# A change to a kernel

A Trainium2 kernel in raw Bass. Each change is traced through the code before it is run; then its result is given, and at the end why.

## The inputs

From the reference program:

~~~python
D_MODEL = 1024
BATCH = 1
SEQ = 512
DEPTH = 1
GRID_W = 64
CTX_LEN = 256
HY_WIDTH = 512
ML_HEADS = 4
ML_DK = 64
ML_DV = 128
ML_WIDTH = ML_HEADS * ML_DV
MIX_WIDTH = HY_WIDTH + ML_WIDTH
HY_COLS = 3 * HY_WIDTH
QK_COLS = ML_HEADS * ML_DK
N_GATES = 4 * ML_HEADS
ML_COLS = 2 * QK_COLS + 2 * ML_WIDTH + N_GATES
IN_COLS = HY_COLS + ML_COLS
SHORT_W = 3
FILTER_EMB = 33
FILTER_HIDDEN = 64
DECAY_TARGET = 1e-2
FAST_DECAY_PCT = 0.3
SLOW_DECAY_PCT = 1.5
CHUNK = 128
GATE_CAP = 15.0
N_EXPERTS = 16
EXPERT_FF = 2048
CAP_FACTOR = 2
EPS = 1e-6
kernel_name = 'hyena_mlstm_ec_moe_diffusion_block'
_drawn_inputs = setup_inputs
def setup_inputs(seed: int = 0) -> dict:
    key = jax.random.key(seed)
    ks = iter(jax.random.split(key, 40))
    def nrm(shape, scale):
        return scale * jax.random.normal(next(ks), shape, jnp.float32)
    D, E, F, H = D_MODEL, N_EXPERTS, EXPERT_FF, ML_HEADS
    f_bias = jnp.linspace(3.0, 6.0, H, dtype=jnp.float32)[None, :]
    ml_gate_b = jnp.concatenate([nrm((DEPTH, H), 0.1), f_bias + nrm((DEPTH, H), 0.1),
                                 nrm((DEPTH, H), 0.1), f_bias + nrm((DEPTH, H), 0.1)], axis=-1)
    return {
        'x': nrm((BATCH, SEQ, D), 1.0),
        'c': nrm((BATCH, D), 1.0),
        'ctx': nrm((BATCH, CTX_LEN, D), 1.0),
        'c_ctx': nrm((D,), 1.0),
        'w_mod': nrm((DEPTH, D, 6 * D), D ** -0.5),
        'b_mod': nrm((DEPTH, 6 * D), 0.01),
        'pre_norm1': 1.0 + nrm((DEPTH, D), 0.05),
        'post_norm1': 1.0 + nrm((DEPTH, D), 0.05),
        'pre_norm2': 1.0 + nrm((DEPTH, D), 0.05),
        'post_norm2': 1.0 + nrm((DEPTH, D), 0.05),
        'w_in': nrm((DEPTH, D, IN_COLS), D ** -0.5),
        'conv_w': nrm((DEPTH, SHORT_W, HY_COLS), SHORT_W ** -0.5),
        'conv_b': nrm((DEPTH, HY_COLS), 0.01),
        'filt_w1': nrm((DEPTH, FILTER_EMB, FILTER_HIDDEN), FILTER_EMB ** -0.5),
        'filt_b1': nrm((DEPTH, FILTER_HIDDEN), 0.1),
        'filt_w2': nrm((DEPTH, FILTER_HIDDEN, FILTER_HIDDEN), FILTER_HIDDEN ** -0.5),
        'filt_b2': nrm((DEPTH, FILTER_HIDDEN), 0.1),
        'filt_w3': nrm((DEPTH, FILTER_HIDDEN, FILTER_HIDDEN), FILTER_HIDDEN ** -0.5),
        'filt_b3': nrm((DEPTH, FILTER_HIDDEN), 0.1),
        'filt_w4': nrm((DEPTH, FILTER_HIDDEN, 2 * HY_WIDTH), 0.02),
        'filt_freq': 1.0 + nrm((DEPTH, FILTER_HIDDEN), 0.05),
        'hyena_bias': nrm((DEPTH, HY_WIDTH), 0.5),
        'ml_gate_b': ml_gate_b,
        'ml_norm': 1.0 + nrm((DEPTH, ML_WIDTH), 0.05),
        'w_out': nrm((DEPTH, MIX_WIDTH, D), MIX_WIDTH ** -0.5),
        'w_router': nrm((DEPTH, D, E), D ** -0.5),
        'w_exp_gate': nrm((DEPTH, E, D, F), D ** -0.5),
        'w_exp_up': nrm((DEPTH, E, D, F), D ** -0.5),
        'w_exp_down': nrm((DEPTH, E, F, D), F ** -0.5),
    }
def setup_inputs(seed=0):
    import zlib
    import numpy as np
    out = dict(_drawn_inputs(seed))
    spreads = {}
    factors = {'post_norm2': 2.71}
    for name, (base, spread) in spreads.items():
        noise = np.random.default_rng([zlib.crc32(name.encode()), seed]).standard_normal(out[name].shape)
        drawn = base * np.exp(spread * noise) if base else spread * noise
        out[name] = jnp.asarray(drawn.astype(out[name].dtype))
    for name, factor in factors.items():
        out[name] = (out[name] * factor).astype(out[name].dtype)
    return out
~~~

## The kernel

This version passes the check below. Parts that the changes do not touch are left out, as marked.

~~~python
import math
from contextlib import ExitStack
import numpy as np
import concourse.bass as bass
from concourse import mybir
F32 = mybir.dt.float32
ALU = mybir.AluOpType
ACT = mybir.ActivationFunctionType
AX = mybir.AxisListType
D, L, LC = 1024, 512, 256
P = 128
KD = D // P
NLT, NCT = L // P, LC // P
NTT = NLT + NCT
HY, DK, DV, NH = 512, 64, 128, 4
QK = NH * DK
GRID_W = 64
E, FF, CAP = 16, 2048, 64
# ... lines 19 to 23 left out
NSLOT, SLOTF = 8, 4096
CH = 512
# ... lines 26 to 33 left out
C_ID, C_UP, C_LO, C_ONE, C_BF, C_BB, C_IO, C_TC = 0, 128, 256, 384, 512, 640, 768, 832
C_COLS = 836
def shape_constants():
    i = np.arange(P)
    cst = np.zeros((P, C_COLS), np.float32)
    cst[:, C_ID:C_ID + P] = np.eye(P)
    cst[:, C_UP:C_UP + P] = i[:, None] <= i[None, :]
    cst[:, C_LO:C_LO + P] = i[:, None] >= i[None, :]
# ... lines 42 to 48 stand in the diff
    quarter = D // 4
    omega = 1.0 / (10000.0 ** (np.arange(quarter, dtype=np.float64) / quarter))
    def emb(n):
        ang = np.arange(n, dtype=np.float64)[:, None] * omega[None, :]
        return np.concatenate([np.sin(ang), np.cos(ang)], axis=-1)
    rows = L // GRID_W
    er, ec = emb(rows), emb(GRID_W)
    pe = np.concatenate([np.broadcast_to(er[:, None, :], (rows, GRID_W, D // 2)),
                         np.broadcast_to(ec[None, :, :], (rows, GRID_W, D // 2))], axis=-1)
    pe = np.ascontiguousarray(pe.reshape(L, D).astype(np.float32))
    w = 2.0 * np.pi * np.arange(L) / L
    f = np.linspace(1e-4, BANDS - 1, BANDS)
    ang = w[:, None] * f[None, :]
    zf = np.concatenate([tpos[:, None].astype(np.float64), np.cos(ang), -np.sin(ang)], axis=-1)
    zft = np.ascontiguousarray(zf[even_odd].T.astype(np.float32))
    lo, hi = math.log(1e-2) / 1.5, math.log(1e-2) / 0.3
    deltas = np.abs(np.linspace(lo, hi, HY, dtype=np.float32))
    dl = np.ascontiguousarray(np.broadcast_to(deltas[None, :], (P, HY)).astype(np.float32))
    a = (np.pi / L) * (even_odd[:, None].astype(np.float64) * (np.arange(L // 2)[None, :] + 0.5))
# ... lines 68 to 73 left out
    return {"cst": cst, "pos": pe, "zft": zft, "dl": dl, "dft": tiles(fwd), "idft": tiles(inv)}
# ... lines 75 to 80 left out
def block_kernel(nc, A, out):
    ctx = ExitStack()
    with ctx:
# ... lines 84 to 88 left out
        def slot(n, a=0, b=SLOTF):
            return ring[:, n * SLOTF + a:n * SLOTF + b]
        xl = sb("xl", NLT * D)
        yacc = sb("yacc", NLT * D)
        moe = sb("moe", 6144)
        fr = sb("fr", 3584)
        g2p = sb("g2p", D)
        cst = sb("cst_sb", C_COLS)
        col = sb("col", 620)
        ident = cst[:, C_ID:C_ID + P]
        ones = cst[:, C_ONE:C_ONE + P]
        x3 = xl[:, :].rearrange("p (c n) -> p c n", c=NLT)
# ... lines 101 to 103 left out
        aff2 = col[:, 168:184].rearrange("p (w k) -> p w k", w=2)
        sst = col[:, 184:190]
        std = col[:, 190:196]
        rst = col[:, 196:202]
        epsc = col[:, 202:203]
        fqt = col[0:FH, 203:204]
        slotm = col[:, 204:268].rearrange("p (e c) -> p e c", e=E)
# ... lines 111 to 113 left out
        rs2 = col[:, 340:344]
# ... lines 115 to 120 left out
        sy = col[:, 576:580]
        sdy = col[:, 580:584]
        ry = col[:, 584:588]
# ... lines 124 to 127 left out
        g1p = slot(2, 3072, 4096)
# ... lines 129 to 175 left out
        us = fr[:, 0:2048].rearrange("p (c n) -> p c n", c=NLT)
        ymt = fr[:, 0:2048].rearrange("p (h t) -> p h t", h=NH)
        ctmp = fr[:, 2048:3072].rearrange("p (b n) -> p b n", b=2)
        tot = fr[:, 2048:2048 + 516].rearrange("p (b c n) -> p b c n", b=2, c=2)
        dab = fr[:, 2570:2578].rearrange("p (b c) -> p b c", b=4)
        ssq = fr[:, 2580:2596]
        mrow = fr[:, 3072:3584]
        gt = moe[:, 3584:4352]
        xst = moe[:, 0:1024].rearrange("p (k n) -> p k n", k=KD)
        sil = moe[:, 1024:2048].rearrange("p (b n) -> p b n", b=2)
        hid = moe[:, 2048:3072].rearrange("p (b n) -> p b n", b=2)
        hdt = moe[:, 3072:4096].rearrange("p (b n) -> p b n", b=2)
        ye = moe[:, 4096:5120]
        psel = moe[:, 5120:5632].rearrange("p (c n) -> p c n", c=NLT)
        pw = fr[:, 2048:2560].rearrange("p (c n) -> p c n", c=NLT)
        pwt = moe[:, 5632:6144].rearrange("p (c n) -> p c n", c=NLT)
        peq = fr[:, 0:512].rearrange("p (c n) -> p c n", c=NLT)
        y3 = yacc[:, :].rearrange("p (c n) -> p c n", c=NLT)
# ... lines 194 to 211 stand in the diff
        d_w = [sem(f"d_w{i}") for i in range(2)]
        d_ring = [sem(f"d_ring{i}") for i in range(NSLOT)]
        d_extra = sem("d_extra")
        d_out = sem("d_out")
# ... lines 216 to 226 stand in the diff
                 "a_pwt", "a_ye", "a_hdt", "a_fsd", "g_ms", "g_zero", "g_kw", "g_sel", "g_cp"]
        S = {n: sem(n) for n in names}
        SLOT_OF = [3, 7, 6, 5, 0, 1, 4, 2]
        NPAIR = E // 2
        TILES = []
        for e2 in range(2):
            for q in range(4):
                TILES += [("g", 4 * e2 + q), ("u", 4 * e2 + q)]
# ... lines 235 to 239 left out
        DONE = [("m", 0), ("m", 1), ("m", 2), ("m", 3), ("m", 4), ("i", 0), ("m", 5), ("i", 1), ("m", 6),
                ("i", 2), ("m", 7), ("i", 3), ("m", 8), ("i", 4), ("m", 9), ("m", 10), ("m", 11), ("i", 5),
                ("o", 0), ("o", 1)]
        def done_count(kind, i):
            return DONE.index((kind, i)) + 1
# ... lines 245 to 257 left out
        def _(sp):
            def rows(dst, r, src, n):
                sp.dma_start(dst[r:r + n, :], src.rearrange("(a b) -> a b", b=P)).then_inc(d_vec2, 16)
            sp.dma_start(cst[:, :], A["cst"]).then_inc(d_cst, 16)
            sp.dma_start(dlb, A["dl"]).then_inc(d_cst, 16)
            sp.wait_ge(S["g_ms"], 1)
# ... lines 264 to 267 left out
            sp.dma_start(fw3[0:FH, :], A["filt_w3"][0]).then_inc(d_taps, 16)
            sp.dma_start(fw4[0:FH, :], A["filt_w4"][0]).then_inc(d_taps, 16)
            sp.dma_start(hyb[0:1, :], A["hyena_bias"]).then_inc(d_taps, 16)
            sp.dma_start(slot(5, 0, 2048), A["dft"]).then_inc(d_dft, 16)
            def weight(n):
                kind, i, at = LOADS[n]
                before = [t[0:2] for t in LOADS[:n] if t[2] == at]
                if before:
                    sp.wait_ge(S["p_w"], done_count(*before[-1]))
# ... lines 277 to 285 left out
                sp.dma_start(dst, src.rearrange("(k p) n -> p k n", p=P)).then_inc(d_w[at], 16)
            for n in range(len(LOADS)):
                if n == 2:
                    sp.dma_start(cx, A["ctx"][0].rearrange("(c p) n -> p c n", p=P)).then_inc(d_ctx, 16)
                    sp.dma_start(x3, A["x"][0].rearrange("(c p) n -> p c n", p=P)).then_inc(d_x, 16)
                    sp.dma_start(xn, A["pos"].rearrange("(c p) n -> p c n", p=P)).then_inc(d_pos, 16)
                if n == 4:
                    sp.dma_start(wgate_sb, w_in[:, 6 * CH:6 * CH + 16].rearrange("(k p) n -> p k n", p=P))\
                        .then_inc(d_gate, 16)
                    sp.dma_start(gb, A["ml_gate_b"][0].partition_broadcast(P)).then_inc(d_gate, 16)
                if n == 6:
                    sp.wait_ge(S["p_htl"], KD)
                    sp.dma_start(slot(6, 1808, 3856), A["idft"]).then_inc(d_inv, 16)
                weight(n)
            def expert_tile(i, pair):
# ... lines 301 to 315 left out
                sp.dma_start(dst, src).then_inc(loaded, 16)
            def used(i, pair):
                kind, st = TILES[i]
                sp.wait_ge(S["p_dn" if kind == "d" else "p_gu"], 8 * pair + st + 1)
            sp.wait_ge(S["p_w"], done_count("i", 5))
            expert_tile(0, 0)
            sp.wait_ge(S["p_inv"], NCH)
            expert_tile(1, 0)
            sp.wait_ge(S["p_num"], 16)
            expert_tile(2, 0)
            expert_tile(3, 0)
            sp.wait_ge(S["v_grow"], 2)
            sp.dma_start(wr.rearrange("p (a b) e -> p a (b e)", b=2), A["w_router"][0].rearrange("(a p b) e -> p a (b e)", p=P, b=2)).then_inc(d_wr, 16)
# ... lines 329 to 335 stand in the diff
            expert_tile(NSLOT, 0)
            for i in range(1, NTI):
                if i != NSLOT:
                    used(i, 0)
                expert_tile((i + NSLOT) % NTI, 0 if i + NSLOT < NTI else 1)
            with sp.Fori(1, NPAIR - 1) as j:
                for i in range(NTI):
                    used(i, j)
# ... lines 344 to 347 left out
            for c in (1, 2, 0, 3):
                if c:
                    sp.wait_ge(S["v_res"], c)
                else:
                    sp.wait_ge(S["g_y0"], 2)
                sp.dma_start(out[0, c * P:(c + 1) * P, :], y3[:, c, :]).then_inc(d_out, 16)
            sp.wait_ge(d_out, 16 * NLT)
        @block.gpsimd
        def _(pool):
# ... lines 357 to 360 left out
            g.memset(moe[:, 5632:5888], 0.0).then_inc(S["g_zero"], 1)
            g.memset(epsc, EPS).then_inc(S["g_zero"], 1)
# ... lines 363 to 368 left out
            for i, (o, norm) in enumerate(((2 * D, "post_norm1"), (5 * D, "post_norm2"))):
                r = 64 * i
                pool.dma_start(brow[r:r + 33:32, :], A["b_mod"][0, o:o + D].rearrange("(a n) -> a n", a=2)).then_inc(d_row, 16)
# ... lines 372 to 385 left out
            def combination(j, first):
# ... lines 387 to 391 left out
                if not first:
                    pool.wait_ge(S["p_pwt"], j)
# ... lines 394 to 397 left out
            pool.wait_ge(S["v_slot"], 2)
            combination(0, True)
            pool.wait_ge(S["p_dn"], 1)
# ... lines 401 to 403 left out
            pool.wait_ge(S["a_y0"], 1)
            g.tensor_tensor(y3[:, 0, :], y3[:, 0, :], g2p[:, :], ALU.mult).then_inc(S["g_y0"], 1)
            pool.wait_ge(S["g_y0"], 1)
            g.tensor_tensor(y3[:, 0, :], y3[:, 0, :], x3[:, 0, :], ALU.add).then_inc(S["g_y0"], 1)
        @block.tensor
        def _(pe):
            mm, tr = nc.tensor.matmul, nc.tensor.transpose
            idn = ident
            users = {}
            def take(b):
                if b in users:
                    pe.wait_ge(*users[b])
            def upper(m):
                return ident[0:m, 0:m]
            pe.wait_ge(d_cst, 32)
            pe.wait_ge(d_vec2, 16 * N_VEC2)
            tr(B[1][:, 0:R2_ROWS], vr2[0:R2_ROWS, :], upper(R2_ROWS)).then_inc(S["p_vt"], 1)
            for n, w in enumerate((fw1[0:FEMB, :], fw2[0:FH, :], fw3[0:FH, :])):
# ... lines 422 to 425 left out
                for half in range(2):
                    if n:
                        pe.wait_ge(S["a_fil"], 2 * n + half - 1)
                    src = fh[0:FH, half * LC:(half + 1) * LC] if n else zft[0:FEMB, half * LC:(half + 1) * LC]
                    mm(B[2 + half][0:FH, (n % 2) * LC:(n % 2 + 1) * LC], w, src, start=True, stop=True).then_inc(S["p_fil"], 1)
                if n == 0:
# ... lines 432 to 434 left out
                    tr(B[0][:, 140:152], vr3[0:12, 1:2 * P:2], upper(12)).then_inc(S["p_vt"], 1)
# ... lines 436 to 451 left out
            def mod_tile(i):
# ... lines 453 to 460 left out
                x.then_inc(S["p_w"], 1)
# ... lines 462 to 469 left out
            def gate_rows(g, n0, b0):
                pe.wait_ge(S["v_grow"], g + 1)
                for h in range(2):
                    take(b0 + h)
                    row = 32 * (n0 + h)
                    mm(B[b0 + h][:, :], ident[:, row:row + 1].to_broadcast([P, P]), mrow[:, :],
                       start=True, stop=True).then_inc(S["p_g1"], 1)
# ... lines 477 to 528 left out
            def hyena_tile(i):
                w = weights("i", i).rearrange("p (k n) -> p k n", k=KD)
                for m in range(NCH):
# ... lines 532 to 534 left out
                    x.then_inc(S["p_hy" if m < NCH - 1 else "p_w"], 1)
# ... lines 536 to 555 left out
            mm(B[0][:, 96:120], ones, lf[:, 1, :, :], start=True, stop=True).then_inc(S["p_cs"], 1)
# ... lines 557 to 559 left out
            tr(B[1][0:64, 0:P], aco, idn).then_inc(S["p_at"], 1)
# ... lines 561 to 569 left out
            for m in range(4):
# ... lines 571 to 576 left out
                if m == 0:
                    pe.wait_ge(S["v_m"], 1)
                    take(1)
                    tr(B[1][0:64, 0:P], mcur, idn).then_inc(S["p_mt"], 1)
# ... lines 581 to 583 left out
            for c in range(NCT):
# ... lines 585 to 587 left out
                x.then_inc(S["p_kc"] if c < NCT - 1 else S["p_w"], 1)
# ... lines 589 to 608 left out
            for t in range(NTT):
# ... lines 610 to 612 left out
                x.then_inc(S["p_v"] if t < NTT - 1 else S["p_w"], 1)
# ... lines 614 to 666 left out
            for c in range(NLT):
# ... lines 668 to 670 left out
                x.then_inc(S["p_o"] if c < NLT - 1 else S["p_w"], 1)
# ... lines 672 to 724 left out
            def project(c, ks, halves=(0, 1)):
                for half in halves:
# ... lines 727 to 732 left out
                    if ks[-1] == KD - 1:
                        x.then_inc(S["p_w" if c == NLT - 1 else "p_y"], 1)
                        users[b] = (S["v_x1"], b + 1)
# ... lines 736 to 740 left out
            for i in range(NLT):
                pe.wait_ge(S["v_hn"], i + 1)
                b = 6 + i % 2
                take(b)
                for h in range(NH):
                    x = tr(B[b][:, h * P:(h + 1) * P], hsum[:, i, h * P:(h + 1) * P], idn)
                x.then_inc(S["p_ytr"], 1)
                users[b] = (S["a_yt"], i + 1)
            mod_turn(2, 6)
            pe.wait_ge(S["a_yt"], NLT)
            project(0, ml_ks)
            gate_rows(1, 2, 6)
# ... lines 753 to 773 stand in the diff
            rows_turned(1)
            project(3, range(KD), (0,))
# ... lines 776 to 809 stand in the diff
                for k in range(4):
                    for c in range(NLT):
                        dk = 4 * g + k
                        x = mm(B[6 + g][:, k * P:(k + 1) * P], x3[:, c, pair_rows(dk)], psel[:, c, :],
                               start=(c == 0), stop=(c == NLT - 1))
                x.then_inc(S["p_xs"], 1)
            def expert_pair(jm, first, last):
                def ring_tile(kind, st):
                    i = TILES.index((kind, st))
                    if first and i == NSLOT:
# ... lines 820 to 822 left out
                    if i % NSLOT == 0 and not (first and i == 0):
                        count = count - 1
                    pe.wait_ge(d_ring[i % NSLOT], 16 * count)
                    return slot(SLOT_OF[i % NSLOT])
                def gate_up(e2):
                    for q in range(4):
                        wg = ring_tile("g", 4 * e2 + q).rearrange("p (k n) -> p k n", k=2)
                        wu = ring_tile("u", 4 * e2 + q).rearrange("p (k n) -> p k n", k=2)
                        if e2 == 0 and q == 0:
                            pe.wait_ge(S["v_xs"], 4 * jm + 8)
# ... lines 833 to 842 left out
                        x.then_inc(S["p_gu"], 1)
                def turn(e2, m):
                    pe.wait_ge(S["v_hid"], 8 * jm + 8 + 4 * e2 + 2 * m + 2)
# ... lines 846 to 848 left out
                    x.then_inc(S["p_ht"], 1)
                def down(e2):
                    turned = S["v_hdt" if e2 else "a_hdt"]
                    for q in range(4):
# ... lines 853 to 864 left out
                        x.then_inc(S["p_dn"], 1)
# ... lines 866 to 878 left out
                x.then_inc(S["p_pwt"], 1)
# ... lines 880 to 890 left out
            def scatter(jm, ns):
                for n in ns:
                    c, half = divmod(n, 2)
# ... lines 894 to 898 left out
                    mm(B[6 + half][:, :], pwt[:, c, :], ye[:, half * CH:(half + 1) * CH],
                       start=True, stop=True).then_inc(S["p_sca"], 1)
# ... lines 901 to 909 left out
        def _(act):
# ... lines 911 to 918 left out
            def link(ins):
                done[0] += 1
                ins.then_inc(S["a_ch"], 1)
                act.wait_ge(S["a_ch"], done[0])
            act.wait_ge(d_cst, 32)
            for c in range(NLT):
                a.activation(dcy[:, c, :], dlb, ACT.Exp, scale=cst[:, C_TC + c:C_TC + c + 1]).then_inc(S["a_dec"], 1)
            for n in range(6):
# ... lines 927 to 930 left out
                a.activation(fh[0:FH, h], fa[0:FH, h], ACT.Sin, scale=TURN).then_inc(S["a_fil"], 1)
            act.wait_ge(S["v_vt"], 2)
            a.activation(mcur[:, 0:16], v1t[:, R_C:R_C + 16], ACT.Tanh, scale=0.5).then_inc(S["a_th"], 1)
            def odd_part(n, p_done, dst, banks, used):
                act.wait_ge(p_done, 2 * n + 1)
                a.activation(dst, B[banks[n][0]][:, :], ACT.Copy).then_inc(used, 1)
            def filter_odd(n):
                odd_part(n, S["p_ksp"], ksp[:, n % 2, n // 2, 1, :], ksp_bank, S["a_ksp"])
            def squares(t):
# ... lines 940 to 944 left out
                a.activation(sq, src, ACT.Square, accum_out=sst[:, t:t + 1]).then_inc(S["a_ss"], 1)
# ... lines 946 to 955 left out
            a.activation(std, sst, ACT.Sqrt, scale=1.0 / D, bias=epsc).then_inc(S["a_std"], 1)
# ... lines 957 to 959 left out
            for k in range(KD):
                act.wait_ge(S["p_htl"], k + 1)
                a.activation(ht[:, k, LC:], B[htl_bank[k]][:, :], ACT.Identity, scale=aff1[:, 0, 0, k:k + 1],
                             bias=aff1[:, 0, 1, k:k + 1]).then_inc(S["a_htl"], 1)
            act.wait_ge(S["p_gt"], 1)
            a.activation(gt[0:16, LC:], B[0][0:16, :], ACT.Copy).then_inc(S["a_gt"], 1)
            a.activation(gt[0:16, 0:LC], B[0][32:48, 0:LC], ACT.Copy).then_inc(S["a_gt"], 1)
# ... lines 967 to 969 left out
            a.activation(lf, lf, ACT.Ln, bias=1.0).then_inc(S["a_lf"], 1)
# ... lines 971 to 977 left out
            for i in range(NCH):
                act.wait_ge(S["p_utr"], i + 1)
                a.activation(us[:, :, i * P:(i + 1) * P], B[i % 2][:, :].rearrange("p (c n) -> p c n", c=NLT),
                             ACT.Copy).then_inc(S["a_us"], 1)
            for g in range(2):
                act.wait_ge(S["p_ktr"], g + 1)
                a.activation(kk[:, NCT + 2 * g:NCT + 2 * g + 2, :],
                             B[g][:, :].rearrange("p (c n) -> p c n", c=2), ACT.Copy).then_inc(S["a_ktr"], 1)
            for t in range(NTT):
                if t < NTT - 1:
                    act.wait_ge(S["p_v"], t + 1)
                else:
                    act.wait_ge(S["p_w"], done_count("i", 4))
                a.activation(v1[:, t, :, 0:DV], B[v_bank[t]][:, :].rearrange("p (h n) -> p h n", h=NH),
                             ACT.Copy).then_inc(S["a_v"], 1)
# ... lines 993 to 997 left out
            def carried(h):
                for n in range(4 * h, 4 * h + 4):
# ... lines 1000 to 1003 left out
                    for c in (2 * cp, 2 * cp + 1):
                        o = (c % 2) * (DV + 1)
                        r = 32 * d + 4 * step_of(d, NCT + c) + h
                        a.activation(tot[:, n % 2, c % 2, :], B[5 + 2 * (n % 2)][:, o:o + DV + 1], ACT.Copy,
                                     scale=ew[:, 0, r:r + 1]).then_inc(S["a_n2"], 1)
            def head_squares(h):
# ... lines 1010 to 1012 left out
                for c in range(NLT):
                    a.activation(usq[:, c, :], hsum[:, c, h * DV:(h + 1) * DV], ACT.Square,
                                 accum_out=ssq[:, NH * c + h:NH * c + h + 1]).then_inc(S["a_hq"], 1)
# ... lines 1016 to 1020 left out
            for c in range(NLT):
                if c < NLT - 1:
                    act.wait_ge(S["p_o"], c + 1)
                else:
                    act.wait_ge(S["p_w"], done_count("i", 5))
                a.activation(og[:, c, :], B[o_bank[c]][:, :], ACT.Tanh, scale=0.5).then_inc(S["a_o"], 1)
# ... lines 1027 to 1031 left out
                head_squares(h)
                if h + 2 < NH:
                    decays(h + 2)
            act.wait_ge(S["a_hq"], NLT * NH)
            a.activation(ssq, ssq, ACT.Sqrt, scale=1.0 / DV, bias=epsc).then_inc(S["a_sq"], 1)
            for c in range(NLT):
                act.wait_ge(S["p_ytr"], c + 1)
                for h in range(NH):
# ... lines 1040 to 1048 stand in the diff
                    if c < NLT - 1:
# ... lines 1050 to 1070 stand in the diff
                    a.activation(xst[:, 4 + k, :], B[7][:, k * P:(k + 1) * P], ACT.Identity,
                                 scale=aff2[:, 0, 4 + k:5 + k], bias=aff2[:, 1, 4 + k:5 + k]).then_inc(S["a_xs"], 1)
            def expert_pair(j, last):
                def silu(e2):
                    act.wait_ge(S["p_gu"], 8 * j + 4 * e2 + 4)
                    for n in range(4):
                        o, i = (slice(CAP, P), slice(0, CAP)) if n % 2 == 0 else (slice(0, CAP), slice(CAP, P))
                        a.activation(sil[o, n // 2, :], B[n][i, :], ACT.Silu).then_inc(S["a_sil"], 1)
                def results(e2):
                    act.wait_ge(S["p_dn"], 8 * j + 4 * e2 + 4)
                    for half in range(2):
                        a.activation(ye[CAP * e2:CAP * (e2 + 1), half * CH:(half + 1) * CH],
                                     B[5][CAP * half:CAP * (half + 1), :], ACT.Copy).then_inc(S["a_ye"], 1)
                silu(0)
                for m in range(2):
                    act.wait_ge(S["p_ht"], 4 * j + m + 1)
                    a.activation(hdt[:, m, :], B[3 if m else 4][:, :], ACT.Copy).then_inc(S["a_hdt"], 1)
                results(0)
                silu(1)
                act.wait_ge(S["p_pwt"], j + 1)
                a.activation(pwt, B[4][:, :].rearrange("p (c n) -> p c n", c=NLT), ACT.Copy).then_inc(S["a_pwt"], 1)
# ... lines 1092 to 1098 left out
            for c in range(NLT):
                act.wait_ge(S["v_yacc"], 8 * (NPAIR - 1) + 2 * c + 2)
                link(a.activation(xst[:, :, :].rearrange("p k n -> p (k n)"), y3[:, c, :], ACT.Square,
                                  accum_out=ss2[:, c:c + 1]))
                a.activation(sd2[:, c:c + 1], ss2[:, c:c + 1], ACT.Sqrt, scale=1.0 / D, bias=epsc).then_inc(S["a_fsd"], 1)
            act.wait_ge(S["v_ry"], 1)
            a.activation(y3[:, 0, :], y3[:, 0, :], ACT.Copy, scale=ry[:, 0:1]).then_inc(S["a_y0"], 1)
        @block.vector
        def _(dve):
            v = nc.vector
            done = [0]
            def link(ins):
                done[0] += 1
                ins.then_inc(S["v_ch"], 1)
                dve.wait_ge(S["v_ch"], done[0])
            def stt(out_, in0, sc, in1, op0, op1):
                return v.scalar_tensor_tensor(out=out_, in0=in0, scalar=sc, in1=in1, op0=op0, op1=op1)
            dve.wait_ge(d_taps, 48)
            v.tensor_tensor(fws[0:FH, 0, :], fw4[0:FH, 0:HY], fw4[0:FH, HY:2 * HY], ALU.add).then_inc(S["v_fws"], 1)
# ... lines 1118 to 1122 left out
            for n in range(6):
# ... lines 1124 to 1131 left out
                if n == 1:
                    dve.wait_ge(S["p_vt"], 2)
                    link(v.tensor_copy(v1t, B[0][:, 0:R1_ROWS]))
                    halves = B[0][:, 128:152].rearrange("p (b n) -> p n b", b=2)
# ... lines 1136 to 1139 left out
            for n, (w, c) in enumerate(TAPS):
                dve.wait_ge(S["p_kf"], n + 1)
                v.tensor_tensor(hpm[:, w, c, :], B[4 + n % 4][:, :], dcy[:, c, :], ALU.mult).then_inc(S["v_kf"], 1)
                if n == 1:
# ... lines 1144 to 1146 left out
                    stt(z, z, 0.5, hyb[0:1, :], ALU.mult, ALU.add).then_inc(S["v_hpm"], 1)
# ... lines 1148 to 1154 left out
            for c in range(NLT):
                v.tensor_tensor(x3[:, c, :], x3[:, c, :], xn[:, c, :], ALU.add).then_inc(S["v_x"], 1)
# ... lines 1157 to 1173 left out
            def mod_rows(r):
                if r < 3:
                    dve.wait_ge(S["p_w"], done_count("m", 4 * r + 3))
                    if r:
                        dve.wait_ge(S["p_modt"], r)
                    if r == 2:
                        dve.wait_ge(S["p_g1"], 2)
# ... lines 1181 to 1194 left out
            for k in range(KD):
                dve.wait_ge(S["p_htc"], k + 1)
                v.tensor_scalar(ht[:, k, 0:LC], B[htc_bank[k]][:, 0:LC], aff1[:, 1, 0, k:k + 1],
                                aff1[:, 1, 1, k:k + 1], ALU.mult, ALU.add).then_inc(S["v_htc"], 1)
# ... lines 1199 to 1205 left out
            def conv(n):
# ... lines 1207 to 1209 left out
                else:
                    dve.wait_ge(S["p_w"], done_count("i", i))
# ... lines 1212 to 1226 left out
            for d in range(2):
                o = d * NTT * 16
                src = B[1][:, o:o + NTT * 16].rearrange("p (s n) -> p s n", s=NTT)[:, :, 8 * d:8 * d + 8]
                bias = gb[:, 8 * d:8 * d + 8].unsqueeze(1).broadcast_to([P, NTT, 8])
                v.tensor_tensor(th[:, d, :, :], src, bias, ALU.add).then_inc(S["v_gsum"], 1)
# ... lines 1232 to 1276 left out
            for c in range(NCT):
                if c < NCT - 1:
                    dve.wait_ge(S["p_kc"], c + 1)
                else:
                    dve.wait_ge(S["p_w"], done_count("i", 3))
                v.tensor_copy(kk[:, c, :], B[kc_bank[c]][:, 0:QK]).then_inc(S["v_kc"], 1)
            def gate_row(g):
# ... lines 1284 to 1288 left out
                for h in range(2):
                    dve.wait_ge(S["p_g1"], 2 * g + h + 1)
                    v.tensor_copy((g1p, g2p)[g][:, h * CH:(h + 1) * CH], B[6 * g + h][:, :]).then_inc(S["v_cp"], 1)
            mod_rows(1)
            dve.wait_ge(S["p_modt"], 2)
            v.tensor_tensor(two(aff2[:, 1, :]), turned(1, 2, 0), two(v1t[:, R_BMOD + 24:R_BMOD + 32]),
                            ALU.add).then_inc(S["v_aff"], 1)
# ... lines 1296 to 1335 left out
            def weights_of(h):
                for d in range(2):
# ... lines 1338 to 1340 left out
                    for c in range(NLT):
                        r = 32 * d + 4 * step_of(d, NCT + c) + h
                        x = stt(ebufs[h % 2][:, d, c * P:(c + 1) * P], B[mb_bank(h, d)][:, c * P:(c + 1) * P], aco[:, r:r + 1],
                                cst[:, (C_BF, C_BB)[d]:(C_BF, C_BB)[d] + P], ALU.subtract, ALU.max)
                    x.then_inc(S["v_d"], 1)
            def times_scores(h):
                dve.wait_ge(S["p_sc"], h + 1)
                for d in range(2):
                    dve.wait_ge(S["a_e"], 2 * h + d + 1)
                    v.tensor_tensor(ebufs[h % 2][:, d, :], ebufs[h % 2][:, d, :], B[score_bank(h)][:, :], ALU.mult).then_inc(S["v_sw"], 1)
            for h in range(2):
# ... lines 1352 to 1361 stand in the diff
                v.tensor_tensor(by_parity, by_parity, B[INV_BANK[i]][:, :].rearrange("p (w t) -> p w t", w=2), ALU.mult)\
                    .then_inc(S["v_inv"], 1)
            def head(h):
                for n in range(4 * h, 4 * h + 4):
                    d, cp = divmod(n % 4, 2)
                    dve.wait_ge(S["a_n2"], 2 * n + 2)
                    t = tot[:, n % 2, :, :]
                    v.tensor_tensor(t, t, B[4 + 2 * (n % 2)][:, 0:2 * (DV + 1)].rearrange("p (c n) -> p c n", c=2),
                                    ALU.add).then_inc(S["v_tot"], 1)
# ... lines 1371 to 1373 left out
                    dd = dab[:, n % 4, :].unsqueeze(2)
                    link(v.tensor_tensor(dd, t[:, :, DV:DV + 1], em.unsqueeze(2), ALU.max))
                    link(stt(dd, t[:, :, DV:DV + 1], -1.0, dd, ALU.mult, ALU.max))
                    link(v.reciprocal(dab[:, n % 4, :], dab[:, n % 4, :]))
                    rb = dab[:, n % 4, :].unsqueeze(2).broadcast_to([P, 2, DV])
# ... lines 1379 to 1381 left out
                    else:
                        link(v.tensor_tensor(t[:, :, 0:DV], t[:, :, 0:DV], rb, ALU.mult))
                        v.tensor_tensor(dst, dst, t[:, :, 0:DV], ALU.add).then_inc(S["v_hs"], 1)
# ... lines 1385 to 1396 left out
            link(v.tensor_scalar(v2t[:, R_MLN:R_MLN + NH], v2t[:, R_MLN:R_MLN + NH], 0.5, None, ALU.mult))
            dve.wait_ge(S["a_sq"], 1)
            link(v.reciprocal(ssq, ssq))
            for c in range(NLT):
                hc = hsum[:, c, :].rearrange("p (h n) -> p h n", h=NH)
                link(v.tensor_tensor(hc, hc, ssq[:, 4 * c:4 * c + 4].unsqueeze(2).broadcast_to([P, NH, DV]), ALU.mult))
                stt(hsum[:, c, :], og[:, c, :], 1.0, hsum[:, c, :], ALU.add, ALU.mult).then_inc(S["v_hn"], 1)
            dve.wait_ge(S["p_modt"], 3)
# ... lines 1405 to 1436 stand in the diff
            link(v.tensor_reduce(sm4, lg, AX.X, ALU.add))
            link(v.reciprocal(rc4, sm4))
# ... lines 1439 to 1459 stand in the diff
                dve.wait_ge(S["v_sel"], 4 * j + 1)
                for e2 in range(2):
                    io = cst[:, C_IO:C_IO + CAP].unsqueeze(1).broadcast_to([P, NLT, CAP])
                    sl = slp[:, 4 * e2:4 * e2 + 4].unsqueeze(2).broadcast_to([P, NLT, CAP])
                    v.tensor_tensor(peq[:, :, CAP * e2:CAP * e2 + CAP], io, sl, ALU.is_equal).then_inc(S["v_sel"], 1)
                dve.wait_ge(S["v_sel"], 4 * j + 3)
                v.tensor_tensor(psel, peq, rs2.unsqueeze(2).broadcast_to([P, NLT, P]), ALU.mult)\
                    .then_inc(S["v_sel"], 1)
            def gathered(j):
                dve.wait_ge(S["p_xs"], 2 * j + 2)
                for k in range(4):
                    v.tensor_scalar(xst[:, k, :], B[6][:, k * P:(k + 1) * P], aff2[:, 0, k:k + 1], aff2[:, 1, k:k + 1],
                                    ALU.mult, ALU.add).then_inc(S["v_xs"], 1)
            def scattered(jm, n):
                c, half = divmod(n, 2)
                dve.wait_ge(S["p_sca"], 8 * jm + n + 1)
                dst = y3[:, c, half * CH:(half + 1) * CH]
                v.tensor_tensor(dst, dst, B[6 + half][:, :], ALU.add).then_inc(S["v_yacc"], 1)
            def expert_pair(jm, first, last):
                def hidden(e2, n):
                    dve.wait_ge(S["a_sil"], 8 * jm + 8 + 4 * e2 + n + 1)
                    o = slice(CAP, P) if n % 2 == 0 else slice(0, CAP)
                    v.tensor_tensor(hid[o, n // 2, :], sil[o, n // 2, :], B[n][o, :], ALU.mult).then_inc(S["v_hid"], 1)
                def turned_hidden(m):
                    dve.wait_ge(S["p_ht"], 4 * jm + 4 + 2 + m + 1)
# ... lines 1485 to 1516 left out
            v.reciprocal(ry[:, 0:1], sd2[:, 0:1]).then_inc(S["v_ry"], 1)
            for c in range(1, NLT):
# ... lines 1519 to 1522 left out
                v.tensor_tensor(y3[:, c, :], y3[:, c, :], x3[:, c, :], ALU.add).then_inc(S["v_res"], 1)
# ... lines 1524 to 1539 left out
~~~

## The check

Each version is built for the chip and then run in the instruction-level simulator with its race detector on. The run must end, and the outputs must be finite and agree with the reference within bounds. A version can fail by a data race, a semaphore race, a deadlock, NaN or inf, wrong values, a read of memory that it has not written, or a refusal by the build. The simulator fills memory that was never written with NaN and refuses most reads of bytes that still belong to an earlier tile. The race detector takes semaphore waits and drains, with what follows from them, as order. Queue order serves between TensorE's matmuls and transposes, except in the row-tile case below; on another engine it does not order a compute instruction's write after an earlier compute instruction's read, whatever the distance. It also counts as data races, when nothing orders them, two engines on one PSUM bank and 32-partition quadrant, reads included; two matmuls from different row tiles of one tiling mode into one bank and quadrant; and two Pool instructions in which different Q7 cores both read or both write the same 16 partitions, the cores being counted from each operand's start partition. A wait on an engine's compute instruction covers its earlier compute instructions. Most reads of SBUF or PSUM bytes last written under another tensor's name are refused, padding included.

## Change 1, to the kernel above

~~~diff
--- before.py
+++ after.py
@@ -42,7 +42,7 @@
     cst[:, C_ONE:C_ONE + P] = 1.0
     cst[:, C_BF:C_BF + P] = np.where(i[:, None] <= i[None, :], 0.0, BIG)
     cst[:, C_BB:C_BB + P] = np.where(i[:, None] >= i[None, :], 0.0, BIG)
-    cst[:, C_IO:C_IO + CAP] = np.arange(CAP)[None, :]
+    cst[:, C_IO:C_IO + CAP] = np.arange(1, CAP + 1)[None, :]
     tpos = np.linspace(0.0, 1.0, L, dtype=np.float32)
     even_odd = np.concatenate([np.arange(0, L, 2), np.arange(1, L, 2)])
     cst[:, C_TC:C_TC + NLT] = -tpos[even_odd].reshape(NLT, P).T
@@ -194,18 +194,23 @@
         B = [ctx.enter_context(nc.psum_tensor(f"B{i}", [P, 512], F32)) for i in range(8)]
         wr = slot(2, 2048, 2176).rearrange("p (k e) -> p k e", k=KD)
         wra = slot(2, 2176, 2304).rearrange("p (k e) -> p k e", k=KD)
-        junk = slot(4, 0, 1024)
+        junk = moe[:, 0:1024]
         x1t = yacc[:, :].rearrange("p (k t) -> p k t", k=KD)
-        lgt = fr[:, 0:512]
         lg = fr[:, 512:576].rearrange("p (c e) -> p c e", c=NLT)
         mx4 = fr[:, 576:580]
         sm4 = fr[:, 580:584]
         rc4 = fr[:, 584:588]
         aft = fr[:, 592:656].rearrange("p (c e) -> p c e", c=NLT)
-        wka = fr[:, 1024:1536]
-        wkb = fr[:, 1536:2048]
-        top8 = fr[:, 656:664]
-        mkt = fr[:, 672:736].rearrange("p (c e) -> p c e", c=NLT)
+        wka = fr[:, 1024:1280]
+        wkb = fr[:, 1280:1536]
+        tops = fr[:, 1536:1600]
+        lows = fr[:, 1600:1664]
+        best = fr[:, 1664:1728]
+        thr = fr[:, 1728:1729]
+        mk2 = fr[:, 1792:1920].rearrange("p (w c e) -> p w c e", w=2, c=NLT)
+        rk2 = fr[:, 1920:2048].rearrange("p (w c e) -> p w c e", w=2, c=NLT)
+        shp = moe[:, 1024:1152].rearrange("p (k e) -> p k e", k=KD)
+        shs = moe[:, 1152:1168]
         d_vec1, d_vec2, d_cst, d_filt = map(sem, ["d_vec1", "d_vec2", "d_cst", "d_filt"])
         d_taps, d_dft, d_inv = map(sem, ["d_taps", "d_dft", "d_inv"])
         d_x, d_pos, d_ctx, d_row, d_gate, d_wr = map(sem, ["d_x", "d_pos", "d_ctx", "d_row", "d_gate", "d_wr"])
@@ -216,11 +221,11 @@
         names = ["p_vt", "p_fil", "p_kf", "p_ksp", "p_w", "p_modt", "p_g1", "p_htl", "p_htc", "p_gt",
                  "p_gtr", "p_cs", "p_at", "p_cm", "p_mt", "p_hy", "p_utr", "p_qk", "p_kc", "p_ktr", "p_v",
                  "p_st", "p_o", "p_usp", "p_inv", "p_sc", "p_mb", "p_num", "p_ytr", "p_y", "p_h2", "p_lg",
-                 "p_lgt", "p_aft", "p_mk", "p_rk", "p_xs", "p_gu", "p_pwt", "p_ht", "p_dn", "p_sca", "v_ch",
+                 "p_aft", "p_th", "p_rk", "p_xs", "p_gu", "p_pwt", "p_ht", "p_dn", "p_sca", "v_ch",
                  "v_vt", "v_arg", "v_hpm", "v_kf", "v_mrow", "v_aff", "v_grow", "v_xn", "v_htc", "v_cpad",
                  "v_gsum", "v_sel", "v_x", "v_ew", "v_cs", "v_at", "v_cum", "v_m", "v_mt",
                  "v_conv", "v_ksp", "v_usp", "a_hq", "v_fws", "v_kc", "v_st", "v_cx", "v_inv", "v_d", "v_sw", "v_tot", "v_hs", "v_hn", "v_x1",
-                 "v_wra", "v_h2", "v_ry", "a_y0", "g_y0", "v_lgt", "v_sub", "v_aft", "v_mk", "v_mkt", "v_slot", "v_xs", "v_hid",
+                 "v_wra", "v_h2", "v_ry", "a_y0", "g_y0", "a_aft", "v_sub", "v_aft", "v_th", "v_mkt", "v_slot", "v_xs", "v_hid",
                  "v_hdt", "v_yacc", "v_res", "v_cp", "a_ch", "a_th", "a_fil", "a_dec", "a_ksp", "a_ss",
                  "a_std", "a_htl", "a_gt", "a_lf", "a_ew", "a_us", "a_qk", "a_ktr", "a_v", "a_o", "a_usp",
                  "a_e", "a_n2", "a_sq", "a_yt", "a_sy", "a_sdy", "a_ss2", "a_h2", "a_exp", "a_xs", "a_sil",
@@ -329,7 +334,6 @@
             sp.wait_ge(S["p_w"], len(DONE))
             expert_tile(4, 0)
             expert_tile(5, 0)
-            sp.wait_ge(S["a_ss2"], NLT)
             expert_tile(6, 0)
             sp.wait_ge(S["p_lg"], NLT)
             expert_tile(7, 0)
@@ -753,21 +757,24 @@
             project(1, ml_ks)
             project(2, ml_ks)
             def rows_turned(c):
-                pe.wait_ge(S["v_x1"], 2 * c + 2)
                 for g in range(2):
+                    pe.wait_ge(S["v_x1"], 2 * c + g + 1)
                     b = 2 * (c % 2) + g
                     take(b)
                     for k in range(4):
                         x = tr(B[b][:, k * P:(k + 1) * P], x3[:, c, pair_rows(4 * g + k)], idn)
                     x.then_inc(S["p_h2"], 1)
-                    users[b] = (S["a_h2"] if g else S["v_h2"], c + 1)
+                    by_act = g == (0 if c == NLT - 1 else 1)
+                    users[b] = (S["a_h2"] if by_act else S["v_h2"], c + 1)
             def logits(c):
-                pe.wait_ge(S["a_h2"], c + 1)
-                pe.wait_ge(S["v_h2"], c + 1)
+                first = "v_h2" if c < NLT - 1 else "a_h2"
+                second = "a_h2" if c < NLT - 1 else "v_h2"
                 if c == 0:
                     take(4)
                 for k in range(KD):
-                    x = mm(B[4][0:E, c * P:(c + 1) * P], wra[:, k, :], x1t[:, k, c * P:(c + 1) * P],
+                    if k % 4 == 0:
+                        pe.wait_ge(S[second if k else first], c + 1)
+                    x = mm(B[4 if c < NLT - 1 else 5][:, c * E:(c + 1) * E], x1t[:, k, c * P:(c + 1) * P], wra[:, k, :],
                            start=(k == 0), stop=(k == KD - 1))
                 x.then_inc(S["p_lg"], 1)
             rows_turned(0)
@@ -776,34 +783,33 @@
             rows_turned(2)
             pe.wait_ge(S["v_wra"], 1)
             logits(0)
+            pe.wait_ge(S["v_wra"], 2)
+            take(5)
+            mm(B[5][:, 0:E], ones, shs, start=True, stop=True).then_inc(S["p_g1"], 1)
             logits(1)
             project(3, range(KD), (1,))
-            take(5)
-            for k in range(KD):
-                mm(B[5][:, NLT * E:(NLT + 1) * E], aff2[:, 1, k:k + 1].to_broadcast([P, P]), wr[:, k, :],
-                   start=(k == 0), stop=(k == KD - 1))
             logits(2)
             rows_turned(3)
             logits(3)
-            pe.wait_ge(S["v_lgt"], 1)
-            for c in range(NLT):
-                x = tr(B[5][:, c * E:(c + 1) * E], lgt[0:E, c * P:(c + 1) * P], upper(E))
-            x.then_inc(S["p_lgt"], 1)
             pe.wait_ge(S["v_aft"], 1)
             take(6)
-            for c in range(NLT):
-                x = tr(B[6][0:E, c * P:(c + 1) * P], aft[:, c, :], idn)
-            x.then_inc(S["p_aft"], 1)
-            pe.wait_ge(S["v_mk"], 1)
             take(7)
             for c in range(NLT):
-                x = tr(B[7][:, c * E:(c + 1) * E], wka[0:E, c * P:(c + 1) * P], upper(E))
-            x.then_inc(S["p_mk"], 1)
+                x = tr(B[6 + c // 2][0:E, (c % 2) * P:(c % 2 + 1) * P], aft[:, c, :], idn)
+                if c % 2:
+                    x.then_inc(S["p_aft"], 1)
+            pe.wait_ge(S["v_th"], 1)
+            take(1)
+            tr(B[1][:, 0:E], thr[0:E, :].to_broadcast([E, P]), upper(E)).then_inc(S["p_th"], 1)
             pe.wait_ge(S["v_mkt"], 1)
             take(0)
-            mm(B[0][:, 0:NLT * E], cst[:, C_UP:C_UP + P], mkt, start=True, stop=False)
+            ranks = B[0][:, 0:2 * NLT * E].rearrange("p (w c e) -> p w c e", w=2, c=NLT)
+            mm(B[0][:, 0:2 * NLT * E], cst[:, C_UP:C_UP + P], mk2.rearrange("p w c e -> p (w c e)"), start=True, stop=False)
             for s in range(1, NLT):
-                x = mm(B[0][:, s * E:NLT * E], ones, mkt[:, 0:NLT - s, :], start=False, stop=(s == NLT - 1))
+                mm(ranks[:, :, s:NLT, :], ones, mk2[:, :, 0:NLT - s, :], start=False, stop=False)
+            for c in range(NLT):
+                x = mm(ranks[:, 1, :, :], ones, mk2[:, 0, c, :].unsqueeze(1).broadcast_to([P, NLT, E]),
+                       start=False, stop=(c == NLT - 1))
             x.then_inc(S["p_rk"], 1)
             pe.wait_ge(S["v_slot"], 2)
             def gather_half(j, g):
@@ -1040,9 +1046,9 @@
                     x = a.activation(ymt[:, h, c * P:(c + 1) * P], B[6 + c % 2][:, h * P:(h + 1) * P], ACT.Copy,
                                      scale=v2t[:, R_MLN + h:R_MLN + h + 1])
                 x.then_inc(S["a_yt"], 1)
-            def x1_half(c):
-                act.wait_ge(S["p_h2"], 2 * c + 2)
-                a.activation(x1t[:, 4:8, c * P:(c + 1) * P], B[2 * (c % 2) + 1][:, :].rearrange("p (k t) -> p k t", k=4),
+            def x1_half(c, g):
+                act.wait_ge(S["p_h2"], 2 * c + g + 1)
+                a.activation(x1t[:, 4 * g:4 * g + 4, c * P:(c + 1) * P], B[2 * (c % 2) + g][:, :].rearrange("p (k t) -> p k t", k=4),
                              ACT.Copy).then_inc(S["a_h2"], 1)
             for c in range(NLT):
                 for half in range(2):
@@ -1050,21 +1056,26 @@
                         act.wait_ge(S["p_y"], 2 * c + half + 1)
                     else:
                         act.wait_ge(S["p_w"], len(DONE) - 1 + half)
-                    link(a.activation(junk[:, 0:CH], B[2 * c + half][:, :], ACT.Square,
-                                      accum_out=(sy if half else sst)[:, c:c + 1]))
-                a.activation(sy[:, c:c + 1], sy[:, c:c + 1], ACT.Identity, bias=sst[:, c:c + 1]).then_inc(S["a_sy"], 1)
-                act.wait_ge(S["a_sy"], c + 1)
-                a.activation(sdy[:, c:c + 1], sy[:, c:c + 1], ACT.Sqrt, scale=1.0 / D, bias=epsc).then_inc(S["a_sdy"], 1)
+                    a.activation(junk[:, 0:CH], B[2 * c + half][:, :], ACT.Square,
+                                 accum_out=(sy if half else sst)[:, c:c + 1]).then_inc(S["a_sy"], 1)
+                    act.wait_ge(S["a_sy"], 2 * c + half + 1)
+                    if half == 0:
+                        link(a.activation(sst[:, c:c + 1], sst[:, c:c + 1], ACT.Identity, scale=1.0 / D, bias=epsc))
+                a.activation(sdy[:, c:c + 1], sy[:, c:c + 1], ACT.Sqrt, scale=1.0 / D, bias=sst[:, c:c + 1])\
+                    .then_inc(S["a_sdy"], 1)
+                if c == NLT - 1:
+                    x1_half(c, 0)
                 act.wait_ge(S["v_x1"], 2 * c + 2)
                 link(a.activation(junk, x3[:, c, :], ACT.Square, accum_out=ss2[:, c:c + 1]))
                 a.activation(sd2[:, c:c + 1], ss2[:, c:c + 1], ACT.Sqrt, scale=1.0 / D, bias=epsc).then_inc(S["a_ss2"], 1)
                 if 1 <= c < 3:
-                    x1_half(c - 1)
+                    x1_half(c - 1, 1)
                 if c == 2:
-                    x1_half(2)
-            x1_half(NLT - 1)
+                    x1_half(2, 1)
             act.wait_ge(S["v_sub"], 1)
             a.activation(lg, lg, ACT.Exp).then_inc(S["a_exp"], 1)
+            act.wait_ge(S["p_aft"], 2)
+            a.activation(wkb[32:32 + E, :], B[7][0:E, 0:2 * P], ACT.Copy).then_inc(S["a_aft"], 1)
             def gathered(j):
                 act.wait_ge(S["p_xs"], 2 * j + 1)
                 for k in range(4):
@@ -1352,10 +1363,10 @@
                 weights_of(h)
                 times_scores(h)
             mod_rows(2)
-            def x1_half(c):
-                dve.wait_ge(S["p_h2"], 2 * c + 1)
-                v.tensor_copy(x1t[:, 0:4, c * P:(c + 1) * P], B[2 * (c % 2)][:, :].rearrange("p (k t) -> p k t", k=4))\
-                    .then_inc(S["v_h2"], 1)
+            def x1_half(c, g):
+                dve.wait_ge(S["p_h2"], 2 * c + g + 1)
+                v.tensor_copy(x1t[:, 4 * g:4 * g + 4, c * P:(c + 1) * P],
+                              B[2 * (c % 2) + g][:, :].rearrange("p (k t) -> p k t", k=4)).then_inc(S["v_h2"], 1)
             def hyena_out(i):
                 dve.wait_ge(S["p_inv"], i + 1)
                 by_parity = x0t[:, i, :].rearrange("p (t w) -> p w t", w=2)
@@ -1405,32 +1416,37 @@
             link(v.tensor_tensor(two(aff2[:, 0, :]), turned(6, 0, 0), two(v1t[:, R_BMOD + 32:R_BMOD + 40]), ALU.add))
             stt(aff2[:, 0, :], aff2[:, 0, :], 1.0, v1t[:, R_PRE2:R_PRE2 + 8], ALU.add, ALU.mult).then_inc(S["v_aff"], 1)
             gate_row(1)
+            def scaled_logits(c):
+                dve.wait_ge(S["p_lg"], c + 1)
+                return stt(lg[:, c, :], B[4 if c < NLT - 1 else 5][:, c * E:(c + 1) * E], rs2[:, c:c + 1], shs, ALU.mult, ALU.add)
             for c in range(NLT):
+                for half in range(2):
+                    dve.wait_ge(S["a_sy"], 2 * c + half + 1)
+                    link(v.tensor_tensor(ctmp[:, half, :], B[2 * c + half][:, :], g1p[:, half * CH:(half + 1) * CH], ALU.mult))
                 dve.wait_ge(S["a_sdy"], c + 1)
                 link(v.reciprocal(ry[:, c:c + 1], sdy[:, c:c + 1]))
                 for half in range(2):
                     h = slice(half * CH, (half + 1) * CH)
-                    t = ctmp[:, half, :]
-                    link(stt(t, B[2 * c + half][:, :], ry[:, c:c + 1], g1p[:, h], ALU.mult, ALU.mult))
-                    v.tensor_tensor(x3[:, c, h], x3[:, c, h], t, ALU.add).then_inc(S["v_x1"], 1)
+                    stt(x3[:, c, h], ctmp[:, half, :], ry[:, c:c + 1], x3[:, c, h], ALU.mult, ALU.add).then_inc(S["v_x1"], 1)
+                if c == NLT - 1:
+                    x1_half(c, 1)
+                    for i in range(NLT - 1):
+                        link(scaled_logits(i))
                 dve.wait_ge(S["a_ss2"], c + 1)
                 link(v.reciprocal(rs2[:, c:c + 1], sd2[:, c:c + 1]))
                 if c == 0:
                     dve.wait_ge(d_wr, 16)
                     v.tensor_tensor(wra, wr, aff2[:, 0, :].unsqueeze(2).broadcast_to([P, KD, E]), ALU.mult)\
                         .then_inc(S["v_wra"], 1)
+                    link(v.tensor_tensor(shp, wr, aff2[:, 1, :].unsqueeze(2).broadcast_to([P, KD, E]), ALU.mult))
+                    v.tensor_reduce(shs, shp.rearrange("p k e -> p e k"), AX.X, ALU.add).then_inc(S["v_wra"], 1)
                 if 1 <= c < 3:
-                    x1_half(c - 1)
+                    x1_half(c - 1, 0)
                 if c == 2:
-                    x1_half(2)
-            x1_half(NLT - 1)
-            dve.wait_ge(S["p_lg"], NLT)
-            v.tensor_copy(lgt[0:E, :], B[4][0:E, :]).then_inc(S["v_lgt"], 1)
-            dve.wait_ge(S["p_lgt"], 1)
-            l5 = B[5][:, 0:NLT * E].rearrange("p (c e) -> p c e", c=NLT)
-            link(v.tensor_tensor(lg, l5, rs2.unsqueeze(2).broadcast_to([P, NLT, E]), ALU.mult))
-            shift = B[5][:, NLT * E:(NLT + 1) * E].unsqueeze(1).broadcast_to([P, NLT, E])
-            link(v.tensor_tensor(lg, lg, shift, ALU.add))
+                    x1_half(2, 0)
+                    dve.wait_ge(S["p_g1"], 5)
+                    link(v.tensor_copy(shs, B[5][:, 0:E]))
+            link(scaled_logits(NLT - 1))
             link(v.tensor_reduce(mx4, lg, AX.X, ALU.max))
             v.tensor_tensor(lg, lg, mx4.unsqueeze(2).broadcast_to([P, NLT, E]), ALU.subtract).then_inc(S["v_sub"], 1)
             dve.wait_ge(S["a_exp"], 1)
@@ -1439,21 +1455,28 @@
             v.tensor_tensor(aft, lg, rc4.unsqueeze(2).broadcast_to([P, NLT, E]), ALU.mult).then_inc(S["v_aft"], 1)
             dve.wait_ge(S["v_aft"], 1)
             v.tensor_copy(affr, aft.rearrange("p c e -> p e c")).then_inc(S["v_slot"], 1)
+            halves = 32 + E
             dve.wait_ge(S["p_aft"], 1)
-            link(v.tensor_copy(lgt[0:E, :], B[6][0:E, :]))
-            cur = lgt
+            link(v.tensor_copy(wkb[0:E, :], B[6][0:E, 0:2 * P]))
+            dve.wait_ge(S["a_aft"], 1)
             for r in range(CAP // 8):
-                nxt = wka if r % 2 == 0 else wkb
-                link(v.max(out=top8[0:E, :], in_=cur[0:E, :]))
-                link(v.match_replace(out=nxt[0:E, :], in_to_replace=top8[0:E, :], in_values=cur[0:E, :], imm_value=-1.0))
-                cur = nxt
-            v.tensor_tensor(wka[0:E, :], cur[0:E, :], lgt[0:E, :], ALU.not_equal).then_inc(S["v_mk"], 1)
-            dve.wait_ge(S["p_mk"], 1)
-            v.tensor_copy(mkt, B[7][:, 0:NLT * E].rearrange("p (c e) -> p c e", c=NLT)).then_inc(S["v_mkt"], 1)
+                cur, nxt = (wkb, wka) if r % 2 == 0 else (wka, wkb)
+                top8 = tops[0:halves, 8 * r:8 * r + 8]
+                link(v.max(out=top8, in_=cur[0:halves, :]))
+                if r < CAP // 8 - 1:
+                    link(v.match_replace(out=nxt[0:halves, :], in_to_replace=top8, in_values=cur[0:halves, :], imm_value=-1.0))
+            link(v.tensor_copy(lows[0:E, :], tops[32:32 + E, ::-1]))
+            link(v.tensor_tensor(best[0:E, :], tops[0:E, :], lows[0:E, :], ALU.max))
+            v.tensor_reduce(thr[0:E, :], best[0:E, :], AX.X, ALU.min).then_inc(S["v_th"], 1)
+            dve.wait_ge(S["p_th"], 1)
+            least = B[1][:, 0:E].unsqueeze(1).broadcast_to([P, NLT, E])
+            v.tensor_tensor(mk2[:, 0, :, :], aft, least, ALU.is_gt)
+            v.tensor_tensor(mk2[:, 1, :, :], aft, least, ALU.is_equal).then_inc(S["v_mkt"], 1)
+            dve.wait_ge(S["v_mkt"], 1)
             dve.wait_ge(S["p_rk"], 1)
-            sl = slotm.rearrange("p e c -> p c e")
-            link(v.tensor_tensor(sl, B[0][:, 0:NLT * E].rearrange("p (c e) -> p c e", c=NLT), mkt, ALU.mult))
-            v.tensor_scalar(slotm, slotm, -1.0, None, ALU.add).then_inc(S["v_slot"], 1)
+            link(v.tensor_tensor(rk2, B[0][:, 0:2 * NLT * E].rearrange("p (w c e) -> p w c e", w=2, c=NLT), mk2, ALU.mult))
+            v.tensor_tensor(slotm.rearrange("p e c -> p c e"), rk2[:, 0, :, :], rk2[:, 1, :, :], ALU.add)\
+                .then_inc(S["v_slot"], 1)
             dve.wait_ge(S["v_slot"], 2)
             def selection(j):
                 v.tensor_copy(slp, slotm[:, bass.ds(2 * j, 2), :].rearrange("p e c -> p (e c)")).then_inc(S["v_sel"], 1)
~~~

### Trace

1. Hunks in order.
 - Constants: `C_IO` holds 1..64 instead of 0..63.
 - Views: `junk` moves from slot 4 to moe[0:1024]. `shp` and `shs` take moe[1024:1168]. `wka`, `wkb`, `tops`, `lows`, `best`, `thr`, `mk2`, `rk2` lie in fr[1024:2048].
 - Names: `p_th`, `a_aft`, `v_th` come; `p_lgt`, `p_mk`, `v_lgt`, `v_mk` go.
 - SP: the `a_ss2` wait before `expert_tile(6, 0)` goes.
 - PE: transposes wait per half; logits come out token-major in B4 (c=0..2) and B5 (c=3). A shift product goes to B5, affinities to B6/B7, the threshold to B1, ranks to B0.
 - ACT: new `a_sy` counts, `x1_half(c, g)`, a copy of B7 to `wkb[32:48]`.
 - DVE: `ctmp` is formed before the norm; logits are scaled per chunk; top-64 runs in two halves; the mask compares with a threshold.

2. Layout in fr. wka 1024:1280, wkb 1280:1536, tops 1536:1600, lows to 1664, best to 1728, thr 1728, mk2 1792:1920, rk2 1920:2048. None overlap; lg, mx4, sm4, rc4, aft end at 656. All lie over `ymt` (fr[0:2048]), which PE reads in `project`. The first write over it is `scaled_logits(0)` at c=3, after `x1_half(3, 1)` waits `p_h2` >= 8. That count comes from `rows_turned(3)`, after `project(3, range(KD), (1,))` on PE, so all readers are done.

3. ACT norm. Per chunk two Squares bring `a_sy` to 2c+1 and 2c+2, each waited, so `junk` is not rewritten early. The Identity gives sst/D + EPS, linked, and Sqrt of sy/D + that bias gives the full root mean square. Every in-place or bias read is behind a wait.

4. DVE chunk loop. Does DVE read B[2c+half] while ACT squares it? `dve.wait_ge(S["a_sy"], 2 * c + half + 1)` puts the read after that bank's Square; ACT then works on another bank, so no PSUM collision of the sort the Trainium skill describes. Is `ctmp` rewritten in chunk c+1 while the stt of chunk c still reads it? `link(v.reciprocal(rs2[:, c:c+1], ...))` stands between, and its wait covers the earlier stt's. The value is y·g1p·ry + x, as before.

5. Transposes. `pair_rows` must follow `wr`'s layout: row = 256a + 2p + b, k = 2a + b. g=0 has k 0..3, columns 0..511, which is half 0, ready at `v_x1` >= 2c+1; g=1 needs 2c+2. Banks: chunk 0 takes B0/B1 after `v_x1` 1 and 2; chunk 2 takes them after `v_h2` 1 and `a_h2` 1. Chunk 3 swaps engines: ACT copies B2 (`p_h2` 7), DVE copies B3 (`p_h2` 8), and `by_act` agrees. Final counts are `v_h2` = 4 and `a_h2` = 4, matching `first` and `second`.

6. Logits and shift. Stationary x1t [128,128] with moving wra [128,16] gives [128 tokens,16], legal. B4 is taken at `v_x1` 5, B5 at `v_x1` 6; the B4 and B5 reads by DVE precede those counts, and ACT's precede `a_sdy` 3. `start` on a second column range clears bits but not data, per the PSUM page of the Trainium skill, so earlier logits survive. Can DVE read B4 while PE writes `logits(2)`? `scaled_logits(0)` runs after `p_h2` 8, issued after `logits(2)`. Can `logits(3)` write B5 while DVE copies the shift? Its first half needs `a_h2` 4, which needs `p_h2` 7, then `v_x1` 7, which follows the linked `v.tensor_copy(shs, B[5][:, 0:E])` of c=2. Closed.

7. Shift value. `shp` is wr times aff2[:,1], reduced over k, then summed over partitions by `ones`; it equals the old broadcast product. PE waits `v_wra` 2. `p_g1` has four increments from `gate_rows`, so this is the fifth, and DVE waits 5. Overwriting `shs` comes after PE's read.

8. Deadlock. At c=2 DVE waits `p_g1` 5; PE before that needs `v_x1` 5 and 6, `v_h2` 1, `a_h2` 1 and `v_wra` 2, all earlier on DVE and ACT. `logits(1)` needs counts 2 and `logits(2)` counts 3, posted in c=2. ACT at c=3 waits `p_h2` 7, behind `project(3, ..., (1,))` and `logits(2)`; neither depends on ACT's later work. DVE at c=3 needs `p_h2` 8, which needs its own `v_x1` 8, already posted. ACT's `p_aft` 2 wait follows `a_exp`. No cycle shows.

9. Slots. `g1p`, `wr`, `wra` are in slot 2, overwritten by `expert_tile(7, 0)` after `p_lg` 4; shp's read of wr precedes `v_wra` 2, the last ctmp read precedes `v_x1` 8. Slot 4 loses its `a_ss2` wait, but junk has left it and `p_w` at len(DONE) still precedes tiles 4 to 6. Other residents of slot 4, and of moe[0:1168] at that time, stand in lines 129 to 175, left out. Later users close: xst (moe[0:1024]) is written after `v_slot` 2, and sil after that.

10. Top-64. DVE rows 0:48 of wkb: 0:16 from B6, 32:48 from B7 via ACT (`a_aft` waited). Are rows 16:32 unwritten? `ymt[:, h, ...]` wrote all 128 partitions of fr there, so they are finite, under the same tensor. wka is written whole for rows 0:48 before it is read. Eight rounds, seven replaces, give two sorted lists of 64; max(a_i, b_(63-i)) is the top 64 of the union and its minimum the 64th value. `lows` is a one-input copy from partition 32 to 0, so `best` has both inputs in quadrant 0. The reversed slice is a step of -1; the printed code does not show how the builder treats it, while the Trainium skill names step -1 as a usable DVE pattern.

11. Threshold. The transpose broadcasts thr[e] to 128 partitions in B1, free after `a_h2` 3. The equality test needs exact values; fp32 transposes and copies carry the value through. B1 is the only PSUM input. `mk2[:,0]` has no increment, but the wait on the next instruction's `v_mkt` covers it.

12. Ranks. UP gives an inclusive prefix, the shifted `ones` products add earlier chunks, and four more add the whole count above threshold to w=1. All columns 0:128 were written by the first matmul, so later ones accumulate. Does it matter that the last `stop` covers w=1 only? On hardware it does not: the Trainium skill says `last_mm` has no observable effect there. Strict winners get 1..G, ties G+1 onward, losers 0; `C_IO` 1..64 matches exactly 64. Most of Pool's `combination` is left out, so whether it uses the same numbering is unseen.

13. Weighing. No fault was found in the printed lines. The riskiest new access is DVE's read of B4/B5 around PE's logits, closed by `p_h2` 8 and the chain through `v_x1` 7. What remains is the hidden occupancy of moe and the builder's view of `::-1`. The forecast is a pass.

Verdict before the run: it passes the check (chance of passing: 77 in 100).

### Result

The version passed the check. It also gave the right result on a Trainium2 chip.

## Why change 1 passed

A near version failed with a data race:

~~~text
PsumBankConflict: PSUM bank conflict (core 0): DVE READ(B0) and the earlier Activation READ(B0) both use PSUM bank 0, partitions 0-31, and nothing orders them: the earlier instruction is Activation instruction #141 and engine DVE is only synchronized with Activation instructions through #140.
Prior Instruction I-2759 : ACT Activation wait:S[p_y]>=1 out=[dt.float32@moe_set:[[6144, 128], [1, 512]], dt.float32@col_set+184:[[620, 128], [1, 1]]] in=[dt.float32@B0_set:[[512, 128], [1, 512]], 0, 1, 0] func=ActivationFunctionType.Square  update:S[a_ch]++1
[cut]
~~~

From that version to this one (the hunks that bear on the fault; 9 others are left out):

~~~diff
--- before.py
+++ after.py
@@ -1055,6 +1057,7 @@
                     else:
                         act.wait_ge(S["p_w"], len(DONE) - 1 + half)
-                    link(a.activation(junk[:, 0:CH], B[2 * c + half][:, :], ACT.Square,
-                                      accum_out=(sy if half else sst)[:, c:c + 1]))
+                    a.activation(junk[:, 0:CH], B[2 * c + half][:, :], ACT.Square,
+                                 accum_out=(sy if half else sst)[:, c:c + 1]).then_inc(S["a_sy"], 1)
+                    act.wait_ge(S["a_sy"], 2 * c + half + 1)
                     if half == 0:
                         link(a.activation(sst[:, c:c + 1], sst[:, c:c + 1], ACT.Identity, scale=1.0 / D, bias=epsc))
@@ -1414,11 +1419,8 @@
             def scaled_logits(c):
                 dve.wait_ge(S["p_lg"], c + 1)
-                return stt(lg[:, c, :], B[5][:, c * E:(c + 1) * E], rs2[:, c:c + 1], shs, ALU.mult, ALU.add)
+                return stt(lg[:, c, :], B[4 if c < NLT - 1 else 5][:, c * E:(c + 1) * E], rs2[:, c:c + 1], shs, ALU.mult, ALU.add)
             for c in range(NLT):
                 for half in range(2):
-                    if c < NLT - 1:
-                        dve.wait_ge(S["p_y"], 2 * c + half + 1)
-                    else:
-                        dve.wait_ge(S["p_w"], len(DONE) - 1 + half)
+                    dve.wait_ge(S["a_sy"], 2 * c + half + 1)
                     link(v.tensor_tensor(ctmp[:, half, :], B[2 * c + half][:, :], g1p[:, half * CH:(half + 1) * CH], ALU.mult))
                 dve.wait_ge(S["a_sdy"], c + 1)
~~~

The easiest place to break was the new early product on DVE, which reads `B[2 * c + half]` while ACT squares the same bank. In this version each Square ends in `.then_inc(S["a_sy"], 1)`, and DVE issues its product only after `dve.wait_ge(S["a_sy"], 2 * c + half + 1)`. ACT's next PSUM read is then in another bank.

The near version had DVE wait on PE alone, `dve.wait_ge(S["p_y"], 2 * c + half + 1)` (or `p_w` for the last chunk). ACT waits for that same PE count. Its message names ACT's Square, I-2759, with `wait:S[p_y]>=1`, reading B0 into moe with its sum at col+184 (`sst`), against a DVE read of B0 ordered with ACT only through #140, one short of #141. The DVE instruction is not named; likely it is the `ctmp` product at c=0, half=0.

The rule comes from the check and the message: two engines on one PSUM bank and quadrant need order, reads included. The Trainium skill's PSUM page agrees that a ScalarE read with a VectorE read collides. Before change 1, DVE first read the bank in an `stt` behind `a_sdy`, which covers both Squares.

The trace in hindsight. Step 4 decided it: it asked whether DVE reads the bank while ACT squares it, and closed that with the `a_sy` wait, the line the near version lacks. Step 13 ranked the B4/B5 reads as riskier, but the near run shows the fault at B0. The pass settles step 10's doubt about how the builder treats the `::-1` slice, and, for this run, step 9's about the unseen residents of slot 4 and moe and step 12's about Pool's numbering. Those steps rested on left-out lines. Step 5's `pair_rows` mapping is likewise inferred, its definition not being printed.

To carry over. When a change moves one engine's PSUM read earlier, check that it waits for the other engine that reads the same bank, and not just for the TensorE count on which both readers wait.
